# A change to a kernel

A Trainium2 kernel in Tile for eight cores. Each change is traced through the code before it is run; then its result is given, and at the end why.

## The reference

~~~python
import jax
import jax.numpy as jnp
from jax import lax
import numpy as np
D_MODEL = 2048
BATCH = 1
SEQ = 512
DEPTH = 1
GRID_W = 64
N_MIXERS = 2
N_NA_LAYERS = (DEPTH + N_MIXERS - 1) // N_MIXERS
N_MLA_LAYERS = DEPTH // N_MIXERS
RMS_EPS = 1e-6
NA_HEADS = 16
NA_HEAD_DIM = 128
NA_WIDTH = NA_HEADS * NA_HEAD_DIM
NA_KH_MAX = 8
NA_KW = 16
MLA_HEADS = 16
Q_LORA_RANK = 512
KV_LORA_RANK = 512
QK_NOPE_DIM = 128
QK_ROPE_DIM = 64
QK_HEAD_DIM = QK_NOPE_DIM + QK_ROPE_DIM
V_HEAD_DIM = 128
MLA_WIDTH = MLA_HEADS * V_HEAD_DIM
MLA_IN_DIM = Q_LORA_RANK + KV_LORA_RANK + QK_ROPE_DIM + MLA_WIDTH
ROPE_THETA = 10000.0
Q_BLOCK = 128
kernel_name = "hybrid_na_mla_sandwich_encoder"
def rms_norm(x, g):
    xf = x.astype(jnp.float32)
    y = xf * lax.rsqrt(jnp.mean(xf * xf, axis=-1, keepdims=True) + RMS_EPS)
    return (y * g.astype(jnp.float32)).astype(x.dtype)
def rope_tables(length):
    inv_freq = 1.0 / (ROPE_THETA ** (jnp.arange(0, QK_ROPE_DIM, 2, dtype=jnp.float32) / QK_ROPE_DIM))
    ang = jnp.arange(length, dtype=jnp.float32)[:, None] * inv_freq[None, :]
    return jnp.cos(ang), jnp.sin(ang)
def apply_rope(x, cos, sin):
    xf = x.astype(jnp.float32)
    x1, x2 = xf[..., 0::2], xf[..., 1::2]
    c, s = cos[None, :, None, :], sin[None, :, None, :]
    out = jnp.stack([x1 * c - x2 * s, x1 * s + x2 * c], axis=-1)
    return out.reshape(x.shape).astype(x.dtype)
def neighbourhood_attention(q, k, v, rpb):
    B, L, H, Dh = q.shape
    rows = L // GRID_W
    kh = min(NA_KH_MAX, rows)
    kw = NA_KW
    qg = q.reshape(B, rows, GRID_W, H, Dh)
    kg = k.reshape(B, rows, GRID_W, H, Dh)
    vg = v.reshape(B, rows, GRID_W, H, Dh)
    col = jnp.arange(GRID_W)
    col_start = jnp.clip(col - kw // 2, 0, GRID_W - kw)
    col_idx = col_start[:, None] + jnp.arange(kw)[None, :]
    dc = col_idx - col[:, None] + (kw - 1)
    scale = Dh ** -0.5
    def one_row(r):
        row_start = jnp.clip(r - kh // 2, 0, rows - kh)
        k_rows = lax.dynamic_slice_in_dim(kg, row_start, kh, axis=1)
        v_rows = lax.dynamic_slice_in_dim(vg, row_start, kh, axis=1)
        k_nb = jnp.take(k_rows, col_idx, axis=2)
        v_nb = jnp.take(v_rows, col_idx, axis=2)
        q_r = lax.dynamic_index_in_dim(qg, r, axis=1, keepdims=False)
        s = jnp.einsum('bqhd,bxqyhd->bhqxy', q_r, k_nb).astype(jnp.float32) * scale
        dr = row_start + jnp.arange(kh) - r + (NA_KH_MAX - 1)
        bias = rpb[:, dr[None, :, None], dc[:, None, :]]
        s = s + bias[None].astype(jnp.float32)
        p = jax.nn.softmax(s.reshape(B, H, GRID_W, kh * kw), axis=-1)
        p = p.reshape(B, H, GRID_W, kh, kw).astype(v.dtype)
        return jnp.einsum('bhqxy,bxqyhd->bqhd', p, v_nb)
    out = lax.map(one_row, jnp.arange(rows))
    return jnp.transpose(out, (1, 0, 2, 3, 4)).reshape(B, L, H * Dh)
def dense_attention(q, k, v, scale):
    B, L, H, Dq = q.shape
    Dv = v.shape[-1]
    nb = L // Q_BLOCK
    qb = jnp.transpose(q.reshape(B, nb, Q_BLOCK, H, Dq), (1, 0, 2, 3, 4))
    def one_block(qi):
        s = jnp.einsum('bqhd,bkhd->bhqk', qi, k).astype(jnp.float32) * scale
        p = jax.nn.softmax(s, axis=-1).astype(v.dtype)
        return jnp.einsum('bhqk,bkhd->bqhd', p, v)
    o = lax.map(one_block, qb)
    return jnp.transpose(o, (1, 0, 2, 3, 4)).reshape(B, L, H * Dv)
def na_mixer(h, w_in, rpb):
    B, L, _ = h.shape
    q, k, v, z = jnp.split(h @ w_in, 4, axis=-1)
    shp = (B, L, NA_HEADS, NA_HEAD_DIM)
    o = neighbourhood_attention(q.reshape(shp), k.reshape(shp), v.reshape(shp), rpb)
    return o, z
def mla_mixer(h, w_in, q_norm, w_q_b, kv_norm, w_kv_b):
    B, L, _ = h.shape
    splits = [Q_LORA_RANK, Q_LORA_RANK + KV_LORA_RANK, Q_LORA_RANK + KV_LORA_RANK + QK_ROPE_DIM]
    c_q, c_kv, k_rope, z = jnp.split(h @ w_in, splits, axis=-1)
    q = (rms_norm(c_q, q_norm) @ w_q_b).reshape(B, L, MLA_HEADS, QK_HEAD_DIM)
    kv = (rms_norm(c_kv, kv_norm) @ w_kv_b).reshape(B, L, MLA_HEADS, QK_NOPE_DIM + V_HEAD_DIM)
    cos, sin = rope_tables(L)
    q = jnp.concatenate([q[..., :QK_NOPE_DIM], apply_rope(q[..., QK_NOPE_DIM:], cos, sin)], axis=-1)
    k_r = apply_rope(k_rope[:, :, None, :], cos, sin)
    k = jnp.concatenate([kv[..., :QK_NOPE_DIM],
                         jnp.broadcast_to(k_r, (B, L, MLA_HEADS, QK_ROPE_DIM))], axis=-1)
    v = kv[..., QK_NOPE_DIM:]
    o = dense_attention(q, k, v, QK_HEAD_DIM ** -0.5)
    return o, z
def setup_float32(seed: int = 0) -> dict:
    key = jax.random.key(0)
    ks = jax.random.split(key, 13)
    def w(k, shape, fan_in):
        return jax.random.normal(k, shape, jnp.float32) * fan_in ** -0.5
    def gain(k, shape):
        return 1.0 + 0.05 * jax.random.normal(k, shape, jnp.float32)
    return {
        "x": jax.random.normal(ks[0], (BATCH, SEQ, D_MODEL), jnp.float32),
        "norm_pre": gain(ks[1], (DEPTH, D_MODEL)),
        "norm_post": gain(ks[2], (DEPTH, D_MODEL)),
        "na_w_in": w(ks[3], (N_NA_LAYERS, D_MODEL, 4 * NA_WIDTH), D_MODEL),
        "na_rpb": 0.1 * jax.random.normal(ks[4], (N_NA_LAYERS, NA_HEADS, 2 * NA_KH_MAX - 1, 2 * NA_KW - 1), jnp.float32),
        "na_w_out": w(ks[5], (N_NA_LAYERS, NA_WIDTH, D_MODEL), NA_WIDTH),
        "mla_w_in": w(ks[6], (N_MLA_LAYERS, D_MODEL, MLA_IN_DIM), D_MODEL),
        "mla_q_norm": gain(ks[7], (N_MLA_LAYERS, Q_LORA_RANK)),
        "mla_w_q_b": w(ks[8], (N_MLA_LAYERS, Q_LORA_RANK, MLA_HEADS * QK_HEAD_DIM), Q_LORA_RANK),
        "mla_kv_norm": gain(ks[9], (N_MLA_LAYERS, KV_LORA_RANK)),
        "mla_w_kv_b": w(ks[10], (N_MLA_LAYERS, KV_LORA_RANK, MLA_HEADS * (QK_NOPE_DIM + V_HEAD_DIM)), KV_LORA_RANK),
        "mla_w_out": w(ks[11], (N_MLA_LAYERS, MLA_WIDTH, D_MODEL), MLA_WIDTH),
    }
def reference_float32(x, norm_pre, norm_post, na_w_in, na_rpb, na_w_out, mla_w_in, mla_q_norm,
              mla_w_q_b, mla_kv_norm, mla_w_kv_b, mla_w_out):
    for i in range(DEPTH):
        h = rms_norm(x, norm_pre[i])
        j = i // N_MIXERS
        if i % N_MIXERS == 0:
            o, z = na_mixer(h, na_w_in[j], na_rpb[j])
            w_out = na_w_out[j]
        else:
            o, z = mla_mixer(h, mla_w_in[j], mla_q_norm[j], mla_w_q_b[j], mla_kv_norm[j], mla_w_kv_b[j])
            w_out = mla_w_out[j]
        y = (o * jax.nn.silu(z)) @ w_out
        x = x + rms_norm(y, norm_post[i])
    return x
_drawn_inputs = setup_float32
def setup_float32(seed=0):
    import zlib
    import numpy as np
    out = dict(_drawn_inputs(seed))
    spreads = {}
    factors = {}
    for name, (base, spread) in spreads.items():
        noise = np.random.default_rng([zlib.crc32(name.encode()), seed]).standard_normal(out[name].shape)
        drawn = base * np.exp(spread * noise) if base else spread * noise
        out[name] = jnp.asarray(drawn.astype(out[name].dtype))
    for name, factor in factors.items():
        out[name] = (out[name] * factor).astype(out[name].dtype)
    return out
def setup_inputs():
    return {k: jnp.asarray(v).astype(jnp.bfloat16) for k, v in setup_float32(0).items()}
def reference(**inputs):
    out = reference_float32(**{k: v.astype(jnp.float32) for k, v in inputs.items()})
    return jax.tree.map(lambda v: v.astype(jnp.bfloat16), out)
~~~

## The kernel

This version passes the check below.

~~~python
import ml_dtypes
import numpy as np
import concourse.bass as bass
from concourse import mybir
from concourse.libnrt import PhysicalAddress, get_dma_mask_from_physical, logical_to_physical_core_id
BF = mybir.dt.bfloat16
F32 = mybir.dt.float32
ACT = mybir.ActivationFunctionType
ALU = mybir.AluOpType
SHARD8 = ("core_a", "core_b", "hbm")
KT = 16
SCALE = 128 ** -0.5
def input_shard_spec():
    return {
        "na_rpb": (None, SHARD8, None, None),
        "na_w_out": (None, None, SHARD8),
        "norm_post": (None, SHARD8),
    }
def mask_table():
    m = np.zeros((2, 8, 8, 4, 8, 8), np.float32)
    for h in range(2):
        for i in range(8):
            for jm in range(4):
                for j in range(8):
                    d = jm * 8 + j - (h * 8 + i)
                    if not 0 <= d <= 15:
                        m[h, :, i, jm, :, j] = 1e30
    return m.reshape(128, 256)
def flip_table():
    f = np.zeros((64, 128), np.float32)
    for p in range(128):
        qr, i = p // 8 % 8, p % 8
        f[(7 - qr) * 8 + 7 - i, p] = -1.0
    return f
def kernel(tc, ins, outs):
    nc = tc.nc
    x, w, wo, out = ins["x"], ins["na_w_in"], ins["na_w_out"], outs[0]
    rb, gpre, gpost = ins["na_rpb"][0], ins["norm_pre"], ins["norm_post"]
    bf16 = ml_dtypes.bfloat16
    const_mask = nc.inline_tensor(mask_table().astype(bf16), name="const_mask")
    const_flip = nc.inline_tensor(flip_table().astype(bf16), name="const_flip")
    const_eye = nc.inline_tensor(np.eye(128).astype(bf16), name="const_eye")
    with tc.sbuf_pool(name="sb", bufs=1) as sb, tc.psum_pool(name="ps", bufs=1) as ps, tc.manual_schedule():
        def bank(name, dt=F32, shape=(128, 512), tag="acc"):
            return ps.tile(list(shape), dt, name=name, tag=tag, bufs=6 if tag == "acc" else 2)
        eye = sb.tile([128, 128], BF, name="eye")
        g16 = sb.tile([16, 128], BF, name="g16")
        nc.gpsimd.dma_start(out=g16[:], in_=gpre[0].rearrange("(j p) -> j p", p=128))
        nc.gpsimd.dma_start(out=eye[:], in_=const_eye[:])
        pids = {nc.scalar: nc.scalar.partition_id(), nc.gpsimd: nc.gpsimd.partition_id()}
        xT = [sb.tile([128, 4, 512], BF, name=f"xT{i}", tag="x", bufs=4) for i in range(4)]
        for k0, nk in ((0, 1), (1, 1), (2, 2), (4, 2), (6, 2), (8, 2), (10, 2), (12, 2), (14, 2)):
            nc.sync.dma_start_transpose(out=xT[k0 // 4][:, k0 % 4:k0 % 4 + nk], in_=x[0, :, k0 * 128:(k0 + nk) * 128])
        def w_load(s, ns, k0, nk, eng=nc.gpsimd):
            t = sb.tile([128, nk, ns, 256], BF, name=f"W{s}_{k0}")
            if ns == 2 and eng is nc.gpsimd:
                eng.dma_start(
                    out=t[:, 0],
                    in_=w[0, k0 * 128:(k0 + nk) * 128, bass.ds(pids[eng] * 256, 4096)].rearrange(
                        "p (s n) -> p s n", s=2)[:, :, 0:256])
            for i in range(ns if ns == 1 or eng is nc.scalar else 0):
                eng.dma_start(
                    out=t[:, :, i],
                    in_=w[0, k0 * 128:(k0 + nk) * 128, bass.ds(pids[eng] * 256 + (s + i) * 2048, 256)].rearrange("(b p) n -> p b n", p=128))
            for i in range(ns):
                W[s + i] += [t[:, b, i] for b in range(nk)]
        W = [[], [], [], []]
        w_load(0, 2, 0, 1, nc.scalar)
        for k in range(1, KT):
            w_load(0, 2, k, 1)
        ones = sb.tile([128, 128], BF, name="ones")
        nc.vector.memset(ones[:], 1.0 / 2048.0)
        wsrc = sb.tile([128, 512], BF, name="wsrc")
        nc.vector.memset(wsrc[:], 0.0)
        eps = sb.tile([128, 1], F32, name="eps")
        nc.vector.memset(eps[:], 1e-6)
        nc.scalar.preload_act_table_set("natural_log_exp_and_others")
        warm = bank("warm", tag="s")
        for i in range(7):
            nc.tensor.matmul(warm[:], ones[:], wsrc[:], start=True, stop=True)
        gt_ps = bank("gtps", BF, (128, KT), "s")
        nc.tensor.transpose(gt_ps[:], g16[:], eye[0:16, 0:16])
        for i in range(2):
            nc.tensor.matmul(warm[:], ones[:], wsrc[:], start=True, stop=True)
        gT = sb.tile([128, KT], F32, name="gT")
        nc.vector.tensor_copy(gT[:], gt_ps[:])
        G = sb.tile([64, 713], BF, name="G")
        nc.sync.dma_start(out=G[:, 0:706], in_=bass.AP(rb.tensor, rb.offset, [[31, 8], [1, 8], [1, 706]]))
        flip = sb.tile([64, 128], BF, name="flip")
        nc.sync.dma_start(out=flip[:], in_=const_flip[:])
        mk = sb.tile([128, 256], BF, name="mk")
        nc.sync.dma_start(out=mk[:], in_=const_mask[:])
        hT = sb.tile([128, KT, 512], BF, name="hT")
        sq = sb.tile([128, KT, 512], BF, name="sq")
        s2 = sb.tile([128, 8, 512], BF, name="s2", tag="s2wo")
        s4 = sb.tile([128, 4, 512], BF, name="s4")
        nb = sb.tile([128, 2, 256], F32, name="nb")
        nbac = sb.tile([128, 2, 128], F32, name="nbac")
        Y = [sb.tile([128, 8, 136], F32, name=f"Y{g}") for g in range(4)]
        qk_ps = [bank(f"qkps{i}") for i in range(4)]
        ss_ps = bank("ssps", tag="s")
        gps = bank("gps", F32, (128, 2, 192), "s")
        def add2(i):
            return s2[:, i], sq[:, 2 * i], sq[:, 2 * i + 1]
        def add4(i):
            return s4[:, i], s2[:, 2 * i], s2[:, 2 * i + 1]
        adds = {3: [add2(0)], 5: [add2(1), add4(0)], 7: [add2(2)], 9: [add2(3), add4(1)], 11: [add2(4)],
                13: [add2(5), add4(2), (s4[:, 3], s4[:, 0], s4[:, 1])], 15: [add2(6), (s2[:, 7], s4[:, 3], s4[:, 2])]}
        for s in (3, 2):
            for k0 in (0, 8):
                w_load(s, 1, k0, 8)
        for t in Y:
            nc.gpsimd.memset(t[:], 0.0)
        def qk_mm(k):
            for s in range(2):
                for hd in range(2):
                    nc.tensor.matmul(qk_ps[s * 2 + hd][:], W[s][k][:, hd * 128:(hd + 1) * 128], hT[:, k],
                                     start=(k == 0), stop=(k == KT - 1))
        for k in range(KT):
            perm = xT[k // 4][:, k % 4].rearrange("p (r m j) -> p m r j", r=8, m=8)
            nc.vector.tensor_scalar(hT[:, k].rearrange("p (m r j) -> p m r j", m=8, r=8), perm, gT[:, k:k + 1], None, ALU.mult)
            nc.scalar.activation(sq[:, k].rearrange("p (m r j) -> p m r j", m=8, r=8), perm, ACT.Square)
            for dst, p, q in adds.get(k, ()):
                nc.vector.tensor_add(dst, p, q)
            if k < KT - 1:
                qk_mm(k)
            if k == 12:
                for hd in range(2):
                    rhs = G[:, hd * 465:hd * 465 + 248].rearrange("p (k c) -> p k c", c=31)[:, :, 0:24]
                    nc.tensor.matmul(gps[:, hd], flip[:], rhs, start=True, stop=True)
        parts = [s2[:, 7], s2[:, 6], sq[:, 14], sq[:, 15]]
        for i, p in enumerate(parts):
            nc.tensor.matmul(ss_ps[:], ones[:], p, start=(i == 0), stop=(i == len(parts) - 1))
        qk_mm(KT - 1)
        for hd in range(2):
            for h in range(2):
                P = slice(h * 64, h * 64 + 64)
                gv = gps[P, hd].rearrange("p (k u j) -> p u k j", u=3, j=8)
                mv = mk[P, :].rearrange("p (u k j) -> p u k j", u=4, k=8)
                dst = nb[P, hd].rearrange("p (u k j) -> p u k j", u=4, k=8)
                nc.vector.tensor_add(dst[:, h:h + 3], mv[:, h:h + 3], gv)
                nc.vector.tensor_copy(dst[:, 3 - 3 * h], mv[:, 3 - 3 * h])
                u0 = 1 - h
                nc.vector.tensor_copy(nbac[P, hd].rearrange("p (u k j) -> p u k j", u=2, k=8), gv[:, u0:u0 + 2])
        R = sb.tile([128, 512], F32, name="R")
        lnr = sb.tile([128, 512], F32, name="lnr")
        nc.scalar.activation(lnr[:], ss_ps[:], ACT.Ln, bias=eps[:])
        nc.scalar.activation(R[:], lnr[:], ACT.Exp, scale=-0.5)
        nc.scalar.preload_act_table_set("exp_and_others")
        WO = sb.tile([128, KT, 256], BF, name="WO", tag="s2wo")
        nc.sync.dma_start(out=WO[:], in_=wo[0].rearrange("(b p) n -> p b n", p=128))
        gp = sb.tile([128, 256], BF, name="gp")
        nc.sync.dma_start(out=gp[:], in_=gpost[0:1, :].to_broadcast([128, 256]))
        xr = []
        for g in range(4):
            t = sb.tile([128, 2048], BF, name=f"xr{g}", tag="x", bufs=4)
            xv = x[0].rearrange("(r g h j) n -> g h r j n", r=8, g=4, h=2)
            for h in range(2):
                nc.sync.dma_start(out=t[h * 64:(h + 1) * 64], in_=xv[g, h])
            xr.append(t)
        qT, kT = [], []
        for hd in range(2):
            t = sb.tile([128, 512], BF, name=f"qT{hd}")
            nc.vector.scalar_tensor_tensor(t[:], qk_ps[hd][:], -SCALE, R[:], ALU.mult, ALU.mult)
            qT.append(t)
            t = sb.tile([128, 512], BF, name=f"kT{hd}")
            nc.vector.tensor_mul(t[:], qk_ps[2 + hd][:], R[:])
            kT.append(t)
        rp = sb.tile([128, 4], F32, name="rp")
        junk = sb.tile([128, 128], F32, name="junk")
        zps = [bank(f"zp{hd}") for hd in range(2)]
        zr = sb.tile([128, 2, 512], BF, name="zr")
        th = sb.tile([128, 2, 512], BF, name="th")
        u = sb.tile([128, 2, 512], BF, name="u")
        def z_mm(hd):
            for k in range(KT):
                nc.tensor.matmul(zps[hd][:], W[3][k][:, hd * 128:(hd + 1) * 128], hT[:, k], start=(k == 0), stop=(k == KT - 1))
        rs = sb.tile([128, 8], F32, name="rs")
        mn = sb.tile([128, 8], F32, name="mn")
        rc = sb.tile([128, 8], F32, name="rc")
        S, E, P, PT = [], {}, {}, []
        def s_mm(hd, b, sp):
            if b < 3:
                q0 = 64 + 128 * b
                nc.tensor.matmul(sp[:, b % 2], qT[hd][:, q0:q0 + 128], kT[hd][:, 128 * b:128 * b + 256], start=True, stop=True)
            else:
                nc.tensor.matmul(sp[0:64, 1, 0:128], qT[hd][:, 0:64], kT[hd][:, 0:128], start=True, stop=True)
                nc.tensor.matmul(sp[64:128, 1, 0:128], qT[hd][:, 448:512], kT[hd][:, 384:512], start=True, stop=True)
        def soft_a(c):
            hd, b = divmod(c, 4)
            n, bias = (256, nb[:, hd]) if b < 3 else (128, nbac[:, hd])
            t = sb.tile([128, n], F32, name=f"tn{c}")
            nc.vector.tensor_tensor_reduce(t[:], bias, S[c // 2][:, b % 2, 0:n], 1.0, 3e38, ALU.add, ALU.min, mn[:, c:c + 1])
            p = sb.tile([128, n], BF, name=f"p{c}")
            nc.scalar.activation(p[:], t[:], ACT.Exp, bias=mn[:, c:c + 1], scale=-1.0, accum_out=rs[:, c:c + 1])
            E[c] = p
        def soft_b(c):
            nc.vector.reciprocal(rc[:, c:c + 1], rs[:, c:c + 1])
            nc.vector.tensor_scalar(E[c][:], E[c][:], rc[:, c:c + 1], None, ALU.mult)
            P[divmod(c, 4)] = E[c]
        def pt_mm(hd):
            pt_ps = bank("ptps", BF, (128, 8, 128))
            for b in range(3):
                for a in range(2):
                    nc.tensor.transpose(pt_ps[:, b * 2 + a], P[hd, b][:, a * 128:(a + 1) * 128], eye[:])
            nc.tensor.transpose(pt_ps[:, 6], P[hd, 3][:], eye[:])
            pt = sb.tile([128, 7, 128], BF, name=f"pt{hd}")
            nc.scalar.copy(pt[:], pt_ps[:, 0:7])
            PT.append(pt)
        def gate(hd):
            nc.scalar.activation(th[:, hd], zr[:, hd], ACT.Tanh, scale=0.5)
            nc.vector.scalar_tensor_tensor(u[:, hd], th[:, hd], 1.0, zr[:, hd], ALU.add, ALU.mult)
        z_mm(0)
        for hd in range(2):
            for pair in range(2):
                S.append(bank(f"sp{hd}{pair}", F32, (128, 2, 256), "acc" if hd else "s"))
                for b in (2 * pair, 2 * pair + 1):
                    s_mm(hd, b, S[-1])
        z_mm(1)
        for g in range(4):
            nc.vector.tensor_tensor_reduce(junk[:], R[:, g * 128:(g + 1) * 128], eye[:], 1.0, 0.0, ALU.mult, ALU.add, rp[:, g:g + 1])
        for c in range(10):
            if c < 8:
                soft_a(c)
            if c == 5:
                nc.vector.tensor_mul(zr[:, 0], zps[0][:], R[:])
            if c >= 2:
                soft_b(c - 2)
        nc.vector.tensor_mul(zr[:, 1], zps[1][:], R[:])
        gate(0)
        v = sb.tile([128, 4, 256], BF, name="v")
        GT = [sb.tile([128, 8, 256], BF, name=f"GT{g}") for g in range(4)]
        vps = {}
        def v_mm(g, k0, k1):
            if k0 == 0:
                vps[g] = bank(f"vp{g}")
            for k in range(k0, k1):
                nc.tensor.matmul(vps[g][:, 0:256], hT[:, k, g * 128:(g + 1) * 128], W[2][k], start=(k == 0), stop=(k == KT - 1))
            if k1 == KT:
                nc.scalar.mul(v[:, g], vps[g][:, 0:256], rp[:, g:g + 1])
        def o_piece(cc, g):
            op = bank("op", F32, (128, 2, 128), "s")
            for hd in range(2):
                hs = slice(hd * 128, hd * 128 + 128)
                lo, hi = op[:, hd, 0:64], op[:, hd, 64:128]
                if g == 0:
                    nc.tensor.matmul(lo, v[:, 0, hs], PT[hd][:, 6, 0:64], start=True, stop=True)
                else:
                    nc.tensor.matmul(lo, v[:, g - 1, hs], PT[hd][:, 2 * g - 2, 64:128], start=True, stop=False)
                    nc.tensor.matmul(lo, v[:, g, hs], PT[hd][:, 2 * g - 1, 64:128], start=False, stop=True)
                if g == 3:
                    nc.tensor.matmul(hi, v[:, 3, hs], PT[hd][:, 6, 64:128], start=True, stop=True)
                else:
                    nc.tensor.matmul(hi, v[:, g, hs], PT[hd][:, 2 * g, 0:64], start=True, stop=False)
                    nc.tensor.matmul(hi, v[:, g + 1, hs], PT[hd][:, 2 * g + 1, 0:64], start=False, stop=True)
            gt = sb.tile([128, 2, 128], BF, name=f"gt{g}")
            nc.vector.scalar_tensor_tensor(gt[:], op[:], 0.5, u[:, :, g * 128:(g + 1) * 128], ALU.mult, ALU.mult)
            return cc.remote_dma_broadcast_einops(
                GT[g][:], gt[:].rearrange("p a b -> p (a b)"), remote_sem=cc.sems[g], repeat="R p f -> S p R f")
        with tc.collective(replica_groups=[list(range(8))], shared_outs=[t[:] for t in GT + Y], sems=8) as cc:
            yps = {}
            yst = [sb.tile([128, 136], F32, name=f"ys{g}") for g in range(4)]
            for t in yst:
                nc.vector.memset(t[:, 128:136], 0.0)
            def y_mm(g, hds):
                if 0 in hds:
                    yps[g] = bank(f"yp{g}")
                for hd in hds:
                    for r in range(8):
                        nc.tensor.matmul(yps[g][:, 0:256], GT[g][:, r, hd * 128:(hd + 1) * 128], WO[:, 2 * r + hd],
                                         start=(hd == 0 and r == 0), stop=(hd == 1 and r == 7))
            def y_send(g):
                ys = yst[g]
                sqj = sb.tile([128, 256], F32, name="sqj", tag="sqj", bufs=2)
                nc.scalar.activation(sqj[:], yps[g][:, 0:256], ACT.Square, accum_out=ys[:, 128:129])
                nc.vector.tensor_mul(ys[:, 0:128].bitcast(BF), yps[g][:, 0:256], gp[:])
                for arm in tc.SwitchCoreId([mybir.EngineType.Pool]):
                    rank = arm.logical % 8
                    dst = PhysicalAddress.from_phys(logical_to_physical_core_id(arm.logical - rank, arm.node_id_4))
                    engines = [e for e in range(16) if get_dma_mask_from_physical(arm.pa.phys, dst.phys) >> e & 1]
                    cc.remote_dma(Y[g][:, rank], ys[:], remote_sem=cc.sems[4 + g], pid=dst.pnc, routing_id=dst.rid,
                                  dma_engine_mask=sum(1 << e for e in engines[:8]))
                    if rank == 0:
                        cc.wait_inc(cc.sems[4 + g], 64, acquire=[Y[g][:]])
            st = sb.tile([128, 4, 3], F32, name="st")
            ov = out[0].rearrange("(r g h j) n -> g h r j n", r=8, g=4, h=2)
            o = [sb.tile([128, 8, 256], BF, name=f"o{g}") for g in range(4)]
            yv = [t[:, :, 0:128].bitcast(BF) for t in Y]
            xg = [t[:].rearrange("p (a b) -> p a b", a=8) for t in xr]
            def stats(g):
                nc.vector.reduce_sum(st[:, g, 0:1], Y[g][:, :, 128:129].rearrange("p a b -> p (a b)"), axis=mybir.AxisListType.X)
                nc.scalar.activation(st[:, g, 1:2], st[:, g, 0:1], ACT.Sqrt, bias=eps[:], scale=1.0 / 2048.0)
                nc.vector.reciprocal(st[:, g, 2:3], st[:, g, 1:2])
            def mul_act(g, a, b):
                nc.scalar.mul(o[g][:, a:b], yv[g][:, a:b], st[:, g, 2:3])
            def mul_dve(g, a, b):
                nc.vector.tensor_scalar(o[g][:, a:b], yv[g][:, a:b], st[:, g, 2:3], None, ALU.mult)
            def add_x(eng, g, a, b):
                eng.tensor_add(o[g][:, a:b], o[g][:, a:b], xg[g][:, a:b])
            def store(g, a=0, b=8):
                for h in range(2):
                    nc.sync.dma_start(out=ov[g, h][:, :, a * 256:b * 256],
                                      in_=o[g][h * 64:(h + 1) * 64, a:b].rearrange("p a b -> p (a b)"))
            pt_mm(0)
            v_mm(0, 0, 16)
            gate(1)
            pt_mm(1)
            v_mm(1, 0, 16)
            v_mm(2, 0, 8)
            i0 = o_piece(cc, 0)
            v_mm(2, 8, 16)
            v_mm(3, 0, 8)
            i1 = o_piece(cc, 1)
            v_mm(3, 8, 16)
            nc.scalar.preload_act_table_set("sqrt_and_others")
            cc.wait_inc(cc.sems[0], i0, acquire=[GT[0][:]])
            y_mm(0, (0,))
            i2 = o_piece(cc, 2)
            i3 = o_piece(cc, 3)
            y_mm(0, (1,))
            cc.wait_inc(cc.sems[1], i1, acquire=[GT[1][:]])
            y_send(0)
            y_mm(1, (0, 1))
            cc.wait_inc(cc.sems[2], i2, acquire=[GT[2][:]])
            y_send(1)
            y_mm(2, (0, 1))
            cc.wait_inc(cc.sems[3], i3, acquire=[GT[3][:]])
            y_send(2)
            stats(0)
            mul_act(0, 6, 8)
            mul_dve(0, 0, 4)
            add_x(nc.vector, 0, 0, 4)
            add_x(nc.gpsimd, 0, 6, 8)
            y_mm(3, (0, 1))
            y_send(3)
            mul_act(0, 4, 6)
            add_x(nc.vector, 0, 4, 6)
            store(0)
            stats(1)
            stats(2)
            for g in (1, 2):
                mul_act(g, 6, 8)
                add_x(nc.gpsimd, g, 6, 8)
                mul_dve(g, 0, 4)
                mul_act(g, 4, 6)
                add_x(nc.vector, g, 0, 4)
                add_x(nc.vector, g, 4, 6)
                store(g)
                if g == 1:
                    stats(3)
            mul_act(3, 6, 8)
            add_x(nc.gpsimd, 3, 7, 8)
            mul_dve(3, 0, 4)
            mul_act(3, 4, 6)
            add_x(nc.vector, 3, 0, 4)
            store(3, 0, 4)
            add_x(nc.vector, 3, 4, 7)
            store(3, 4, 8)
~~~

## The check

Each version is built for the chip and then run in the instruction-level simulator with its race detector on. The run must end, and the outputs must be finite and agree with the reference within bounds. A version can fail by a data race, a semaphore race, a deadlock, NaN or inf, wrong values, a read of memory that it has not written, or a refusal by the build. The simulator fills memory that was never written with NaN and refuses most reads of bytes that still belong to an earlier tile. Tile gives a tile its slot at its first write; tiles of one tag take their slots in the order in which the code first writes them, while other ready work may be reordered; a deadlock over slots is found when the kernel is built.

## Change 1, to the kernel above

~~~diff
--- before.py
+++ after.py
@@ -53,12 +53,12 @@
             nc.sync.dma_start_transpose(out=xT[k0 // 4][:, k0 % 4:k0 % 4 + nk], in_=x[0, :, k0 * 128:(k0 + nk) * 128])
         def w_load(s, ns, k0, nk, eng=nc.gpsimd):
             t = sb.tile([128, nk, ns, 256], BF, name=f"W{s}_{k0}")
-            if ns == 2 and eng is nc.gpsimd:
+            if ns == 2:
                 eng.dma_start(
                     out=t[:, 0],
                     in_=w[0, k0 * 128:(k0 + nk) * 128, bass.ds(pids[eng] * 256, 4096)].rearrange(
                         "p (s n) -> p s n", s=2)[:, :, 0:256])
-            for i in range(ns if ns == 1 or eng is nc.scalar else 0):
+            for i in range(ns if ns == 1 else 0):
                 eng.dma_start(
                     out=t[:, :, i],
                     in_=w[0, k0 * 128:(k0 + nk) * 128, bass.ds(pids[eng] * 256 + (s + i) * 2048, 256)].rearrange("(b p) n -> p b n", p=128))
@@ -96,7 +96,7 @@
         s4 = sb.tile([128, 4, 512], BF, name="s4")
         nb = sb.tile([128, 2, 256], F32, name="nb")
         nbac = sb.tile([128, 2, 128], F32, name="nbac")
-        Y = [sb.tile([128, 8, 136], F32, name=f"Y{g}") for g in range(4)]
+        Y = [sb.tile([128, 8, 272], BF, name=f"Y{g}") for g in range(4)]
         qk_ps = [bank(f"qkps{i}") for i in range(4)]
         ss_ps = bank("ssps", tag="s")
         gps = bank("gps", F32, (128, 2, 192), "s")
@@ -105,7 +105,8 @@
         def add4(i):
             return s4[:, i], s2[:, 2 * i], s2[:, 2 * i + 1]
         adds = {3: [add2(0)], 5: [add2(1), add4(0)], 7: [add2(2)], 9: [add2(3), add4(1)], 11: [add2(4)],
-                13: [add2(5), add4(2), (s4[:, 3], s4[:, 0], s4[:, 1])], 15: [add2(6), (s2[:, 7], s4[:, 3], s4[:, 2])]}
+                13: [add2(5), add4(2), (s4[:, 3], s4[:, 0], s4[:, 1])], 14: [add2(6), (s4[:, 0], s4[:, 3], s4[:, 2])],
+                15: [add2(7), add4(3)]}
         for s in (3, 2):
             for k0 in (0, 8):
                 w_load(s, 1, k0, 8)
@@ -128,9 +129,8 @@
                 for hd in range(2):
                     rhs = G[:, hd * 465:hd * 465 + 248].rearrange("p (k c) -> p k c", c=31)[:, :, 0:24]
                     nc.tensor.matmul(gps[:, hd], flip[:], rhs, start=True, stop=True)
-        parts = [s2[:, 7], s2[:, 6], sq[:, 14], sq[:, 15]]
-        for i, p in enumerate(parts):
-            nc.tensor.matmul(ss_ps[:], ones[:], p, start=(i == 0), stop=(i == len(parts) - 1))
+        nc.vector.tensor_add(s4[:, 1], s4[:, 0], s4[:, 3])
+        nc.tensor.matmul(ss_ps[:], ones[:], s4[:, 1], start=True, stop=True)
         qk_mm(KT - 1)
         for hd in range(2):
             for h in range(2):
@@ -259,9 +259,9 @@
                 GT[g][:], gt[:].rearrange("p a b -> p (a b)"), remote_sem=cc.sems[g], repeat="R p f -> S p R f")
         with tc.collective(replica_groups=[list(range(8))], shared_outs=[t[:] for t in GT + Y], sems=8) as cc:
             yps = {}
-            yst = [sb.tile([128, 136], F32, name=f"ys{g}") for g in range(4)]
+            yst = [sb.tile([128, 272], BF, name=f"ys{g}") for g in range(4)]
             for t in yst:
-                nc.vector.memset(t[:, 128:136], 0.0)
+                nc.vector.memset(t[:, 256:272], 0.0)
             def y_mm(g, hds):
                 if 0 in hds:
                     yps[g] = bank(f"yp{g}")
@@ -272,8 +272,8 @@
             def y_send(g):
                 ys = yst[g]
                 sqj = sb.tile([128, 256], F32, name="sqj", tag="sqj", bufs=2)
-                nc.scalar.activation(sqj[:], yps[g][:, 0:256], ACT.Square, accum_out=ys[:, 128:129])
-                nc.vector.tensor_mul(ys[:, 0:128].bitcast(BF), yps[g][:, 0:256], gp[:])
+                nc.scalar.activation(sqj[:], yps[g][:, 0:256], ACT.Square, accum_out=ys[:, 256:258].bitcast(F32))
+                nc.vector.tensor_mul(ys[:, 0:256], yps[g][:, 0:256], gp[:])
                 for arm in tc.SwitchCoreId([mybir.EngineType.Pool]):
                     rank = arm.logical % 8
                     dst = PhysicalAddress.from_phys(logical_to_physical_core_id(arm.logical - rank, arm.node_id_4))
@@ -285,10 +285,10 @@
             st = sb.tile([128, 4, 3], F32, name="st")
             ov = out[0].rearrange("(r g h j) n -> g h r j n", r=8, g=4, h=2)
             o = [sb.tile([128, 8, 256], BF, name=f"o{g}") for g in range(4)]
-            yv = [t[:, :, 0:128].bitcast(BF) for t in Y]
+            yv = [t[:, :, 0:256] for t in Y]
             xg = [t[:].rearrange("p (a b) -> p a b", a=8) for t in xr]
             def stats(g):
-                nc.vector.reduce_sum(st[:, g, 0:1], Y[g][:, :, 128:129].rearrange("p a b -> p (a b)"), axis=mybir.AxisListType.X)
+                nc.vector.reduce_sum(st[:, g, 0:1], Y[g][:, :, 256:258].bitcast(F32).rearrange("p a b -> p (a b)"), axis=mybir.AxisListType.X)
                 nc.scalar.activation(st[:, g, 1:2], st[:, g, 0:1], ACT.Sqrt, bias=eps[:], scale=1.0 / 2048.0)
                 nc.vector.reciprocal(st[:, g, 2:3], st[:, g, 1:2])
             def mul_act(g, a, b):
@@ -325,29 +325,32 @@
             y_send(1)
             y_mm(2, (0, 1))
             cc.wait_inc(cc.sems[3], i3, acquire=[GT[3][:]])
-            y_send(2)
-            stats(0)
-            mul_act(0, 6, 8)
-            mul_dve(0, 0, 4)
-            add_x(nc.vector, 0, 0, 4)
-            add_x(nc.gpsimd, 0, 6, 8)
-            y_mm(3, (0, 1))
-            y_send(3)
-            mul_act(0, 4, 6)
-            add_x(nc.vector, 0, 4, 6)
-            store(0)
-            stats(1)
-            stats(2)
-            for g in (1, 2):
+            def main(g):
                 mul_act(g, 6, 8)
                 add_x(nc.gpsimd, g, 6, 8)
                 mul_dve(g, 0, 4)
+                add_x(nc.vector, g, 0, 4)
                 mul_act(g, 4, 6)
-                add_x(nc.vector, g, 0, 4)
-                add_x(nc.vector, g, 4, 6)
-                store(g)
-                if g == 1:
-                    stats(3)
+            stats(0)
+            main(0)
+            y_send(2)
+            add_x(nc.vector, 0, 4, 6)
+            store(0)
+            y_mm(3, (0, 1))
+            stats(1)
+            mul_dve(1, 0, 4)
+            mul_act(1, 6, 8)
+            add_x(nc.gpsimd, 1, 6, 8)
+            y_send(3)
+            add_x(nc.vector, 1, 0, 4)
+            mul_act(1, 4, 6)
+            add_x(nc.vector, 1, 4, 6)
+            store(1)
+            stats(2)
+            main(2)
+            stats(3)
+            add_x(nc.vector, 2, 4, 6)
+            store(2)
             mul_act(3, 6, 8)
             add_x(nc.gpsimd, 3, 7, 8)
             mul_dve(3, 0, 4)
~~~

### Trace

1. Diff in order.
 - `w_load`: the `eng is nc.gpsimd` test goes, so the scalar-queue load of W0_0 becomes one merged DMA into `t[:, 0]`.
 - `Y`: four tiles go from [128, 8, 136] F32 to [128, 8, 272] BF.
 - `adds`: new k=14 entry, changed k=15 entry, with `s4[:, 0]` reused and `s4[:, 3]` rewritten.
 - `parts`: four matmuls into `ss_ps` become one vector add into `s4[:, 1]` and one matmul.
 - `yst`, its memset, `y_send`, `yv`, `stats`: BF containers with the sum of squares as two BF columns bitcast to F32.
 - Tail: new helper `main`; `y_send(2)` and `y_send(3)` move behind parts of the output work.

2. Merged weight load. Only `w_load(0, 2, 0, 1, nc.scalar)` changes path. `t` is [128, 1, 2, 256], so `t[:, 0]` is [128, 2, 256]. The source is 128 rows by `bass.ds(pid * 256, 4096)`, split with s=2 into n=2048, columns 0:256. That gives pid·256 for q and pid·256+2048 for k, as the removed loop gave with (s+i)·2048. For pid 7 the slice ends at 1792+4096=5888, inside 8192. `pids` has a key for `nc.scalar`. The second loop now runs zero trips for ns=2 and two-column appends to `W[0]`, `W[1]` still follow. It is a plain BF copy with no cast, legal from ACT by the Trainium skill's DMA page. Both halves of the tile have a writer.

3. Square sums. Does reuse of `s4` lose or double a term? By hand:
 - k=3: s2[0] = sq0+sq1. k=5: s2[1], s4[0] = sq0..3. k=7: s2[2]. k=9: s2[3] = sq6+sq7, s4[1] = sq4..7. k=11: s2[4].
 - k=13: s2[5] = sq10+sq11, s4[2] = sq8..11, s4[3] = s4[0]+s4[1] = sq0..7.
 - k=14: s2[6] = sq12+sq13, s4[0] = s4[3]+s4[2] = sq0..11.
 - k=15: s2[7] = sq14+sq15, s4[3] = s2[6]+s2[7] = sq12..15.
 - after the loop: s4[1] = s4[0]+s4[3] = sq0..15.
 Every square enters once. The old s4[3] is read at k=14, before k=15 overwrites it, on the same vector queue in that order, with Tile tracking the reuse. sq14 and sq15 are written by ACT in the same trip before their add is issued.

4. Does the BF sum cost accuracy? Each partition adds 16 positive squares through a few BF roundings of about 2^-9 relative; the `ones` matmul then averages 128 partitions in F32. The error in R stays well below one BF step. These are pairwise `tensor_add`s of the same kind as those kept, not a reduction with an accumulator.

5. `ss_ps` and slots. One matmul with start=True, stop=True clears and overwrites the bank, so no stale bits matter. `gps` is still first written at k=12, ahead of `ss_ps`; tag "s" order is unchanged. `s2` is last read by `add4(3)` at k=15, earlier than before, so WO (16·256·2 = 8192 bytes, equal to s2) gets its slot after that.

6. Y layout. 8·136·4 = 4352 bytes and 8·272·2 = 4352 bytes, so space does not move. `ys` is 136·4 = 544 = 272·2. Values sit in BF columns 0:256, bytes 0..511. The sum sits in columns 256:258, bytes 512..515, a multiple of 4, so the F32 view is aligned. The memset covers columns 256:272, the former F32 128:136. `accum_out` then writes the sum and `tensor_mul` the 256 products, so all 272 columns have a writer before the send.

7. Does the F32 view in `stats` address properly? `Y[g][:, :, 256:258]` steps 272 BF over a; halved, that is 136 F32 over a with one element, offset 128. This equals the old `128:129` view, and merging (a b) gives 8 elements. The outer steps, the column count 2 and the offset are even, so the bitcast is exact. `reduce_sum` writes F32.

8. Can raw F32 bits viewed as BF count as NaN? The low half-word of a sum may hold a BF NaN pattern. Only the DMA carries the tile as BF through that column; both ends are BF, so no cast occurs and bytes move. The compute instructions read that column solely through F32. The printed lines show no arithmetic on those halves; whether a finiteness test looks at a DMA's elements is not shown, which leaves some doubt.

9. Tail, cross-core waits. Core 0's Pool waits inside `y_send(g)` for 64 on `sems[4 + g]`: 8 senders × 8 engines. Could core 0 stall something others need? `o_piece` 0..3 and waits on `sems[0..3]` all come before `stats(0)`. Other cores never wait for Y. `stats(0)` on core 0 needs only the eight `y_send(0)`, each issued before its core's `stats(0)`. `stats(1)`, now ahead of `y_send(3)`, needs `y_send(1)`, also earlier on every core. `stats(2)` follows `y_send(2)`, and `stats(3)` follows `y_send(3)`. No wait precedes its own increment, so no cycle forms.

10. Local queues. `main(0)` puts a Pool add before `y_send(2)`; it needs ACT's mul of o[0][6:8], which needs `stats(0)`, already released by the Pool wait in `y_send(0)`. ACT's Square for group 2 comes after `main(0)`'s muls and needs yp2, already issued on PE. yp3 is the 18th "acc" tile (index 17) and takes the slot of index 11, `vp1`, whose reader `nc.scalar.mul` is long before. yp2, at index 16, stays in another slot while `y_send(2)` reads it. `sqj` has two slots and ACT writes in order.

11. Output coverage. Group 0: `main` multiplies 0:4, 4:6, 6:8 and adds 0:4, 6:8; then 4:6 is added, then `store(0)`. Group 1: mul 0:4, 6:8, 4:6 and adds 6:8, 0:4, 4:6, then store. Group 2: `main`, `stats(3)`, add 4:6, store. Group 3 keeps its lines, with `stats(3)` before them. Every column is scaled and added once, and tracked by Tile across ACT, DVE, Pool and SP.

12. Forecast. Nothing found gives a missing term, unwritten byte, cycle or illegal operand. The riskiest new access is the F32 sum inside a BF tile; `ys[:, 256:258].bitcast(F32)` and `Y[g][:, :, 256:258].bitcast(F32)` name the same aligned four bytes, and the copy has one dtype on both sides. A pass is expected.

Verdict before the run: it passes the check (chance of passing: 77 in 100).

### Result

The version produced NaN or inf.

~~~text
concourse.bass_interp.WorkerFailure: Worker process crashed during simulation: 1 (exit code 1), 2 (exit code 1), 3 (exit code 1), 4 (exit code 1), 6 (exit code 1), 7 (exit code 1)
Worker 1 raised bass_rust.NonfiniteError: ys0_485 has 2 nan elements, 0.005744485294117647%
(The other workers' errors are in this exception's `raised`, and on stderr.)
~~~

## Trying a fix

Worker 1 found 2 nan elements in `ys0_485`, 0.005744 per cent. As 2 / (128 · 272) = 0.0057445 per cent, the elements were counted as BF. Step 8 left this open: the low half-word of a finite F32 sum can be a BF NaN pattern. `accum_out=ys[:, 256:258].bitcast(F32)` puts such sums in a tile that the change declares BF, and `cc.remote_dma` then takes `ys[:]` as BF, the likely place of the report. A repair can give the sum an F32 element wherever the whole tile is accessed. Packed BF products are safe there: an F32 word made of two finite BF values has a finite high half, so is finite. `Y` receives the same bits, so both declarations and their views are changed alike. A view at the DMA alone would leave `shared_outs` naming BF tiles.

~~~diff
--- before.py
+++ after.py
@@ -97,5 +97,5 @@
         nb = sb.tile([128, 2, 256], F32, name="nb")
         nbac = sb.tile([128, 2, 128], F32, name="nbac")
-        Y = [sb.tile([128, 8, 272], BF, name=f"Y{g}") for g in range(4)]
+        Y = [sb.tile([128, 8, 136], F32, name=f"Y{g}") for g in range(4)]
         qk_ps = [bank(f"qkps{i}") for i in range(4)]
         ss_ps = bank("ssps", tag="s")
@@ -260,7 +260,7 @@
         with tc.collective(replica_groups=[list(range(8))], shared_outs=[t[:] for t in GT + Y], sems=8) as cc:
             yps = {}
-            yst = [sb.tile([128, 272], BF, name=f"ys{g}") for g in range(4)]
+            yst = [sb.tile([128, 136], F32, name=f"ys{g}") for g in range(4)]
             for t in yst:
-                nc.vector.memset(t[:, 256:272], 0.0)
+                nc.vector.memset(t[:, 128:136], 0.0)
             def y_mm(g, hds):
                 if 0 in hds:
@@ -273,6 +273,6 @@
                 ys = yst[g]
                 sqj = sb.tile([128, 256], F32, name="sqj", tag="sqj", bufs=2)
-                nc.scalar.activation(sqj[:], yps[g][:, 0:256], ACT.Square, accum_out=ys[:, 256:258].bitcast(F32))
-                nc.vector.tensor_mul(ys[:, 0:256], yps[g][:, 0:256], gp[:])
+                nc.scalar.activation(sqj[:], yps[g][:, 0:256], ACT.Square, accum_out=ys[:, 128:129])
+                nc.vector.tensor_mul(ys[:, 0:128].bitcast(BF), yps[g][:, 0:256], gp[:])
                 for arm in tc.SwitchCoreId([mybir.EngineType.Pool]):
                     rank = arm.logical % 8
@@ -286,8 +286,8 @@
             ov = out[0].rearrange("(r g h j) n -> g h r j n", r=8, g=4, h=2)
             o = [sb.tile([128, 8, 256], BF, name=f"o{g}") for g in range(4)]
-            yv = [t[:, :, 0:256] for t in Y]
+            yv = [t[:, :, 0:128].bitcast(BF) for t in Y]
             xg = [t[:].rearrange("p (a b) -> p a b", a=8) for t in xr]
             def stats(g):
-                nc.vector.reduce_sum(st[:, g, 0:1], Y[g][:, :, 256:258].bitcast(F32).rearrange("p a b -> p (a b)"), axis=mybir.AxisListType.X)
+                nc.vector.reduce_sum(st[:, g, 0:1], Y[g][:, :, 128:129].rearrange("p a b -> p (a b)"), axis=mybir.AxisListType.X)
                 nc.scalar.activation(st[:, g, 1:2], st[:, g, 0:1], ACT.Sqrt, bias=eps[:], scale=1.0 / 2048.0)
                 nc.vector.reciprocal(st[:, g, 2:3], st[:, g, 1:2])
~~~

The sum becomes a whole F32 element at column 128 of `ys` and `Y`, and only the 256 products are read as BF, as in the version that passed. Bytes per partition stay 544 and 4352, so space does not move. The merged weight load, the single `ss_ps` matmul and the reordered tail remain. What the crash could still hide is a fault in that tail, whose sends and `stats` calls keep a sound order by the code, so a pass is likely. Chance of passing: 92 in 100.

The patched version passed the check.

The pass confirms that these views end the report; which instruction raised it stays unproven. Bytes and positions sent are unchanged, so the patch only quiets the check, for a program that does the same; it was not run on a chip. It gives up the BF declarations of `Y` and `yst`; the merged load, square sums and tail stay. That `Y` needed its hunks is not proven, since no run tested them alone.

## Why change 1 failed

The deciding rule comes from the message: the check judges the bytes that an access takes as BF under the BF dtype, whether or not any arithmetic reads them so. A low half is a NaN when its eight exponent bits are all ones and its fraction is nonzero, about once in 256. Before the change the F32 declarations protected these lines, with a BF view on the products only. A chip would meet no fault here: a same-dtype DMA copies the bytes and `stats` reads them as fp32.

The trace in hindsight. Step 8 asked the right question, "Can raw F32 bits viewed as BF count as NaN?", and then let it go because the halves meet no arithmetic and because the test's reach "is not shown". The check lists NaN or inf as a failure of its own, apart from wrong values. Counting would have settled the odds: 128 sums × 4 tiles at 1/256 gives about two NaN patterns per core, so a hit on some core was close to certain. Step 12 then called this the riskiest access and closed it on alignment, which does not bear on it.

Step 9 is also false where "Core 0's Pool waits inside `y_send(g)`": `cc.wait_inc` there executes nothing itself, and later accesses to `Y[g]` wait for its count. Step 10's "released by the Pool wait" repeats that. The no-cycle finding survives. Step 3 is loose where it has `sq14` written in the same trip as its add: `sq14` is written in trip 14 and added in trip 15, which harms nothing. The sums of step 3, the bytes of step 6 and the slot count of step 10 recount correctly.

To carry over. When a change redeclares a tile that mixes packed bf16 values with raw fp32 sums, check every element under the dtype of the tile and of each access that covers it: fp32 low halves read as bf16 give NaN about once in 256, whereas finite bf16 pairs read as fp32 stay finite.
